# A change to a kernel

A Trainium2 kernel in raw Bass. Each change is traced through the code before it is run; then its result is given, and at the end why.

## The inputs

From the reference program:

~~~python
D_MODEL = 1024
BATCH = 1
SEQ = 256
DEPTH = 2
N_HEADS = 16
N_KV_GROUPS = 2
HEADS_PER_GROUP = N_HEADS // N_KV_GROUPS
HEAD_DIM = 64
N_KV_PARTS = 6
N_BRANCH = 3
L_CMP = 32
STRIDE_CMP = 16
L_SLC = 64
N_SEL = 16
WINDOW = 512
Q_CHUNK = 64
CONV_WIDTH = 31
FFN_HIDDEN = -(-(8 * D_MODEL) // (3 * 256)) * 256
EPS = 1e-6
NEG = -1e30
FORCE = 1e9
DEPTH_2 = 1
N_MEM = 256
D_MIX = D_MODEL
ML_HEADS = 4
ML_DH = D_MIX // 2 // ML_HEADS
ML_W = ML_HEADS * ML_DH
ML_CHUNK = 64
CONV_W = 4
FX_HEADS = 8
FX_DH = (D_MIX - ML_W) // FX_HEADS
FX_W = FX_HEADS * FX_DH
Q_BLOCK = 128
X_HEADS = 4
X_DH = D_MODEL // X_HEADS
D_FF = 4 * D_MODEL
IN_SIZES = (2 * ML_W, ML_W, ML_W, ML_HEADS, ML_HEADS, FX_W, FX_W, FX_W, FX_HEADS)
IN_COLS = 4 * ML_W + 2 * ML_HEADS + 3 * FX_W + FX_HEADS
_drawn_inputs = setup_inputs
def setup_inputs(seed=0):
    out = dict(first_inputs(seed))
    for name, value in second_inputs(seed + 1).items():
        if name != "x":
            out[name + "_2"] = value
    return out
def setup_inputs(seed=0):
    import zlib
    import numpy as np
    out = dict(_drawn_inputs(seed))
    spreads = {}
    factors = {'a_ln_b': 3.12,
     'cmp_pos_k': 8.0,
     'b_norm': 4.921,
     'ml_conv_b_2': 8.0,
     'ml_b_i_2': 64.0,
     'ml_b_f_2': 34.936,
     'fx_b_f_2': 26.168,
     'ln_x_2': 5.077,
     'ln_mem_2': 3.583}
    for name, (base, spread) in spreads.items():
        noise = np.random.default_rng([zlib.crc32(name.encode()), seed]).standard_normal(out[name].shape)
        drawn = base * np.exp(spread * noise) if base else spread * noise
        out[name] = __import__('jax').numpy.asarray(drawn.astype(out[name].dtype))
    for name, factor in factors.items():
        out[name] = (out[name] * factor).astype(out[name].dtype)
    return out
~~~

## The kernel

This version passes the check below. Parts that the changes do not touch are left out, as marked.

~~~python
from contextlib import ExitStack
import concourse.bass as bass
from concourse import mybir
F32 = mybir.dt.float32
F32R = mybir.dt.float32r
ACT = mybir.ActivationFunctionType
ALU = mybir.AluOpType
AX = mybir.AxisListType
P = 128
S, D = 256, 1024
TT = S // P
KT = D // P
EPS = 1e-6
NEG = -1e30
TAPS, TAPS2 = 31, 4
# ... lines 16 to 18 left out
HEADS, GROUPS, DH = 16, 2, 64
NCMP = 15
MLH, MLD = 4, 128
FXH = 8
XH = 4
# ... lines 24 to 26 left out
TAPG = 8
# ... lines 28 to 32 left out
CONV, FFN0, NSA, FFN1, MID, IN2, MEM, CROSS, FF, LAST = range(10)
def build_kernel(nc, a, out):
    col, n = {}, 0
    for name, rows in VECS:
        col[name] = n
# ... lines 38 to 40 left out
    with ctx:
        def sb(name, shape, dt=F32):
# ... lines 43 to 45 left out
        def sem(name):
            return ctx.enter_context(nc.semaphore(name))
# ... lines 48 to 54 left out
        actf = act[:, :]
        PAD = TAPS - 1
        u = sb("u", [P, KT, PAD + S])
        v = sb("v", [P, KT, S])
        vf = v[:, :, :].rearrange("p a b -> p (a b)")
        qT = sb("qT", [P, KT, S])
        qTf = qT[:, :, :].rearrange("p a b -> p (a b)")
        gain_row = sb("gain_row", [P, D])
        gain_ml = sb("gain_ml", [P, MLH * MLD])
        ident = sb("ident", [P, P])
        ones = sb("ones", [P, P])
        mean_w = sb("mean_w", [P, P])
        vecT = sb("vecT", [P, P])
        tapT = sb("tapT", [P, KT, TAPS + TAPS2])
# ... lines 69 to 73 left out
        nhalf = sb("nhalf", [P, 8])
        posT = sb("posT", [P, 2, 32])
        soft = sb("soft", [P, 2, 800])
        softf = soft[:, :, :].rearrange("p a b -> p (a b)")
        pt = sb("pt", [P, 2, 1024])
        ptf = pt[:, :, :].rearrange("p a b -> p (a b)")
        ssq = sb("ssq", [P, 20])
        msq = sb("msq", [P, 20])
        root_diag = sb("root_diag", [P, TT, P])
        rstd = sb("rstd", [P, 20])
        gates = sb("gates", [P, TT, 48])
        phi2 = sb("phi2", [P, 2, DH])
# ... lines 86 to 94 left out
        gate_bias = sb("gate_bias", [FXH, 3])
# ... lines 96 to 105 stand in the diff
        BIAS = 416
        biases = actf[:, 0:HEADS * BIAS].rearrange("p (h c) -> p h c", c=BIAS)
        k2 = vf[:, 0:1024].rearrange("p (g b k) -> p g b k", g=GROUPS, b=2)
        vtok = vf[:, 1024:1536].rearrange("p (t b c) -> p t b c", t=TT, b=2)
        memk = actf[:, 0:2048].rearrange("p (f m) -> p f m", m=S)
# ... lines 111 to 120 left out
        NSA_PIECES = [slice(256, 271), slice(0, 128), slice(128, 256),
                      slice(272, 287), slice(288, 544), slice(544, 800)]
        raw_loaded = [sem(f"raw_loaded{i}") for i in range(RAWS)]
        split_hi = sem("split_hi")
        split_lo = sem("split_lo")
# ... lines 126 to 131 stand in the diff
        gains_loaded = sem("gains_loaded")
# ... lines 133 to 136 left out
        conv_link = sem("conv_link")
        conv_dve = sem("conv_dve")
        silu_hi = sem("silu_hi")
        silu_lo = sem("silu_lo")
# ... lines 141 to 143 left out
        pool_step = sem("pool_step")
        consts_built = sem("consts_built")
        bias_built = sem("bias_built")
        h_ready = sem("h_ready")
        ss_ready = sem("ss_ready")
        ms_ready = sem("ms_ready")
        rstd_ready = sem("rstd_ready")
# ... lines 151 to 155 left out
        pre_turned = sem("pre_turned")
        pre_copied = sem("pre_copied")
# ... lines 158 to 160 left out
        diag_built = sem("diag_built")
        diag_used = sem("diag_used")
        conv_out = sem("conv_out")
# ... lines 164 to 169 stand in the diff
        silu_ready = sem("silu_ready")
        pads_zero = sem("pads_zero")
# ... lines 172 to 211 left out
        chunks, chunk_of, freed, is_split, used_cols = [], {}, [], [], []
# ... lines 213 to 222 left out
        def wide(stage, w, start, width, by=None):
# ... lines 224 to 294 left out
            def through(c):
                while at[0] <= min(c, len(chunks) - 1):
                    if is_split[at[0]]:
                        emit(at[0], nth[at[0]])
                    at[0] += 1
# ... lines 300 to 319 left out
            return [(t, c) for c in range(2) for t in range(TT)]
# ... lines 321 to 338 stand in the diff
                sp.dma_start(h[:, t, :], a["x"][0].rearrange("(t p) n -> p t n", p=P)[:, t, :]
                             ).then_inc(x_loaded[t], 16)
            for c, parts in enumerate(chunks):
                if c >= RAWS:
                    last = c - RAWS
                    if is_split[last]:
                        sp.wait_ge(split_lo, nth[last] + 1)
                    else:
# ... lines 347 to 352 stand in the diff
                             scaled[:, t, :]).then_inc(out_stored, 16)
# ... lines 354 to 363 stand in the diff
            nc.gpsimd.memset(valid[:, :], 1.0).then_inc(pool_step, 1)
            nc.gpsimd.memset(ones[:, :], 1.0).then_inc(pool_step, 1)
            nc.gpsimd.iota(dist8[:, 0:P], pattern=[[8, P]], base=0, channel_multiplier=-8,
                           allow_small_or_imprecise_dtypes=True).then_inc(pool_step, 1)
            nc.gpsimd.iota(dist8[:, P:3 * P], pattern=[[8, 2 * P]], base=-8 * P, channel_multiplier=-8,
                           allow_small_or_imprecise_dtypes=True).then_inc(pool_step, 1)
# ... lines 370 to 377 stand in the diff
            for m in (dist8, causal):
# ... lines 379 to 381 left out
            mask(causalT[:, 0:2 * P], [[1, 2 * P]], 0, -1)
# ... lines 383 to 399 stand in the diff
                slope = 2.0 ** (-8.0 * (i + 1) / HEADS)
# ... lines 401 to 407 left out
            nc.gpsimd.tensor_scalar(den[:, 4, :], den[:, 3, :], 1.0 / MLD, EPS, ALU.mult,
                                    ALU.add).then_inc(ml_ms, 1)
            pool.wait_ge(ml_ms, 1)
            nc.gpsimd.tensor_tensor(den[:, 5, :], den[:, 4, :], nhalf[:, :], ALU.pow).then_inc(ml_rstd, 1)
            for k in (CROSS, FF, LAST):
                root(k)
        @block.scalar
# ... lines 415 to 430 stand in the diff
                    sc.wait_ge(*freed[of_split[m - SPLITS]])
# ... lines 432 to 435 left out
            def squares(k, src, ready, between=None):
                idx = turning.index(k) if k in turning else None
                def diagonal(t):
                    if idx:
                        sc.wait_ge(turned, 4 * idx)
                    sc.wait_ge(rstd_ready, TT * k + t + 1)
                    nc.scalar.activation(root_diag[:, t, :], ident[:, :], ACT.Copy,
                                         scale=rstd[:, TT * k + t:TT * k + t + 1]).then_inc(root_diag_ready, 1)
                for t in range(TT):
                    ready(t)
                    nc.scalar.activation(scaled[:, t, :], src[:, t, :], ACT.Square, scale=D ** -0.5,
                                         accum_out=ssq[:, TT * k + t:TT * k + t + 1]).then_inc(ss_ready, 1)
# ... lines 448 to 468 left out
            sc.wait_ge(consts_built, 1)
            squares(CONV, h, lambda t: sc.wait_ge(x_loaded[t], 16))
# ... lines 471 to 483 stand in the diff
            for ft in range(KT):
# ... lines 485 to 487 left out
                    sc.wait_ge(glu_done, ft - 3)
# ... lines 489 to 505 stand in the diff
                                     ACT.Square).then_inc(squared, 1)
# ... lines 507 to 513 stand in the diff
                                     ).then_inc(silu_ready, 1)
            def ffn_act(which):
                stage = f"ffn{which}"
                for ft in range(FT):
# ... lines 518 to 520 left out
                    nc.scalar.activation(softf[:, b], bank[ft % 4][:, 0:S], ACT.Silu).then_inc(gate_act, 1)
# ... lines 522 to 553 left out
            def nsa_exp(i):
                s = soft[:, i % 2, :]
                sc.wait_ge(shifted, i + 1)
                for n, piece in enumerate(NSA_PIECES):
                    x = nc.scalar.activation(s[:, piece], s[:, piece], ACT.Exp, scale=-1.0,
                                             bias=nmax[:, i % 2, n:n + 1], accum_out=rsum[:, i % 2, n:n + 1])
                x.then_inc(exp_done, 1)
            def nsa_evac(i):
                sc.wait_ge(p_turned, i + 1)
                if i >= 2:
                    sc.wait_ge(pv_done, i - 1)
                nc.scalar.activation(pt[:, i % 2, 384:768], bank[5][:, 0:384], ACT.Copy)
                nc.scalar.activation(pt[0:NCMP, i % 2, 768 + P:1024], bank[5][0:NCMP, 384:512],
                                     ACT.Copy).then_inc(pt_act, 1)
            def out_hi(pv, dst, src):
# ... lines 569 to 579 stand in the diff
            sc.wait_ge(shifted, HEADS)
# ... lines 581 to 587 left out
            sc.dma_start(gain_row[:, :], a["ln_f_2"].rearrange("(a n) -> a n", a=1)
                         .broadcast_to([P, D])).then_inc(last_gain_loaded, 16)
# ... lines 590 to 627 left out
            for i in range(MLH):
# ... lines 629 to 631 left out
                nc.scalar.activation(w[:, S:3 * P], w[:, S:3 * P], ACT.Exp,
                                     bias=rcol[:, 1, i:i + 1]).then_inc(ml_exp, 1)
            sc.wait_ge(ml_copied, MLH + 1)
            nc.scalar.activation(mlsq, num[:, :, 0:MLD], ACT.Square).then_inc(act_link, 1)
            def fx_exp(i):
                n, s = HEADS + i, soft[:, i % 2, :]
                sc.wait_ge(shifted, n + 1)
                nc.scalar.activation(s[:, 0:P], s[:, 0:P], ACT.Exp, scale=-1.0, bias=nmax[:, i % 2, 0:1],
                                     accum_out=rsum[:, i % 2, 0:1])
                nc.scalar.activation(s[:, P:3 * P], s[:, P:3 * P], ACT.Exp, scale=-1.0,
                                     bias=nmax[:, i % 2, 1:2],
                                     accum_out=rsum[:, i % 2, 1:2]).then_inc(exp_done, 1)
            def fx_evac(i):
                n = HEADS + i
                sc.wait_ge(p_turned, n + 1)
                if i < 2:
                    sc.wait_ge(ml_num, MLH)
                else:
                    sc.wait_ge(pv_done, n - 1)
# ... lines 651 to 660 stand in the diff
            for t in range(TT):
                sc.wait_ge(ml_turned, t + 1)
                nc.scalar.activation(xn[0][:, 0:MLH, tok(t)], bank[4 + t][:, :].rearrange("p (h c) -> p h c", h=MLH),
# ... lines 664 to 671 left out
            def x_exp(i):
                n = HEADS + FXH + i
                sc.wait_ge(shifted, n + 1)
                for t in range(TT):
                    x = nc.scalar.activation(soft[:, i % 2, S * t:S * t + S], bank[4 + i % 2][:, S * t:S * t + S],
                                             ACT.Exp, scale=XSCALE, bias=nmax[:, i % 2, 2 + t:3 + t],
                                             accum_out=rsum[:, i % 2, t:t + 1])
                x.then_inc(exp_done, 1)
# ... lines 680 to 684 left out
                nc.scalar.activation(pt[:, i % 2, 0:512], bank[6 + i % 2][:, :], ACT.Copy).then_inc(pt_act, 1)
# ... lines 686 to 695 stand in the diff
            h_squares(FF)
# ... lines 697 to 710 left out
        def _(ve):
            links = [0]
            def link(x):
                links[0] += 1
                x.then_inc(dve_link, 1)
                ve.wait_ge(dve_link, links[0])
# ... lines 717 to 734 left out
            def add(k):
                last = last_before(k)
                through(last + 1)
                for n, (t, c) in enumerate(ends(k)):
                    ve.wait_ge(acc_done, 4 * residuals.index(k) + n + 1)
                    part = h[:, t, 512 * c:512 * c + 512]
                    x = nc.vector.tensor_tensor(part, part, bank[4 + 2 * t + c][:, :], ALU.add)
                    if c == 1:
                        x.then_inc(h_ready, 1)
            nc.vector.memset(gate_bias[:, :], 0.0).then_inc(pads_zero, 1)
# ... lines 745 to 756 stand in the diff
                through(chunk_of["pw1"][ft] + 2)
                ve.wait_ge(gate_act, ft + 1)
                b = col["a_pw1_b"] + ft
                nc.vector.scalar_tensor_tensor(
# ... lines 761 to 775 stand in the diff
                        if j == 0:
# ... lines 777 to 787 stand in the diff
            for j in range(2):
# ... lines 789 to 801 stand in the diff
                part = (slice(None), slice(2 * g, 2 * g + 2))
                nc.vector.tensor_copy(xn[0][part], v[part]).then_inc(silu_hi, 1)
                ve.wait_ge(silu_hi, g + 1)
                less_hi(xn[1][part], v[part], xn[0][part]).then_inc(silu_lo, 1)
# ... lines 806 to 845 left out
            def nsa_shift(i):
                ve.wait_ge(score_done, i + 1)
                ve.wait_ge(bias_built, i + 1)
                if i >= 2:
                    ve.wait_ge(p_turned, i - 1)
                for n, piece in enumerate(NSA_PIECES):
                    t, branch = n // 3, n % 3
                    if branch == 0:
                        src, bias = bank[i % 2][:, piece], biases[:, i, 3 * P + 16 * t:3 * P + 16 * t + NCMP]
                    elif t == 0:
                        src, bias = bank[i % 2][:, piece], biases[:, i, 0:P]
                    else:
                        src, bias = bank[2 + i % 2][:, S * (branch - 1):S * branch], biases[:, i, P:3 * P]
                    x = nc.vector.tensor_tensor_reduce(out=soft[:, i % 2, piece], in0=src, in1=bias,
                                                       scale=-DH ** -0.5, scalar=3e38, op0=ALU.add, op1=ALU.min,
                                                       accum_out=nmax[:, i % 2, n:n + 1])
                x.then_inc(shifted, 1)
            def nsa_weigh(i):
                ve.wait_ge(exp_done, i + 1)
                b = i % 2
                link(nc.vector.reciprocal(rcol[:, 0, 0:6], rsum[:, b, :]))
                link(nc.vector.tensor_tensor(coef[:, b, :].rearrange("p (t n) -> p t n", t=TT),
                                             rcol[:, 0, 0:6].rearrange("p (t n) -> p t n", t=TT),
                                             gate_of[:, :, :, i], ALU.mult))
                for n, piece in enumerate(NSA_PIECES):
                    x = nc.vector.tensor_scalar(soft[:, b, piece], soft[:, b, piece], coef[:, b, n:n + 1],
                                                None, ALU.mult)
                x.then_inc(weighed, 1)
            def nsa_evac(i):
                ve.wait_ge(p_turned, i + 1)
                if i >= 2:
                    ve.wait_ge(pv_done, i - 1)
                nc.vector.tensor_copy(pt[:, i % 2, 0:384], bank[4][:, 0:384])
                nc.vector.tensor_copy(pt[0:NCMP, i % 2, 768:768 + P], bank[4][0:NCMP, 384:512]).then_inc(pt_dve, 1)
            def nsa_out(ft):
# ... lines 881 to 892 stand in the diff
            norm(FFN1)
            glu(1)
            add(MID)
            through(last_before(MID) + 2)
            ve.wait_ge(gains_loaded, 32)
            for t in range(TT):
                ve.wait_ge(rstd_ready, TT * MID + t + 1)
# ... lines 900 to 905 left out
            for group in range(2):
                through(chunk_of["ml_qk"][2 * group + 1] + 2)
                ve.wait_ge(in2_act, 2 * group + 2)
                for j in range(TAPS2):
                    for f in range(4):
                        ft = 4 * group + f
                        src = u[:, ft, PAD - TAPS2 + 1 + j:PAD - TAPS2 + 1 + j + S]
# ... lines 913 to 1011 left out
            def fx_shift(i):
                n = HEADS + i
                ve.wait_ge(score_done, n + 1)
                if i >= 2:
                    ve.wait_ge(p_turned, n - 1)
                s, b = soft[:, i % 2, :], bank[2 * (i % 2)]
                nc.vector.tensor_tensor_reduce(out=s[:, 0:P], in0=b[:, 0:P], in1=causal[:, 0:P],
                                               scale=-DH ** -0.5, scalar=3e38, op0=ALU.add, op1=ALU.min,
                                               accum_out=nmax[:, i % 2, 0:1])
                nc.vector.tensor_tensor_reduce(out=s[:, P:3 * P], in0=b[:, P:3 * P], in1=causal[:, P:3 * P],
                                               scale=-DH ** -0.5, scalar=3e38, op0=ALU.add, op1=ALU.min,
                                               accum_out=nmax[:, i % 2, 1:2]).then_inc(shifted, 1)
            def row_weigh(n, i, pieces):
                ve.wait_ge(exp_done, n + 1)
                link(nc.vector.reciprocal(coef[:, i % 2, 0:2], rsum[:, i % 2, 0:2]))
                for t, piece in enumerate(pieces):
                    x = nc.vector.tensor_scalar(soft[:, i % 2, piece], soft[:, i % 2, piece],
                                                coef[:, i % 2, t:t + 1], None, ALU.mult)
                x.then_inc(weighed, 1)
# ... lines 1031 to 1041 stand in the diff
                    ve.wait_ge(act_link, 4)
                    nc.vector.tensor_reduce(den[:, 3, :], mlsq, AX.X, ALU.add).then_inc(ml_sq, 1)
# ... lines 1044 to 1052 left out
            for t in range(TT):
                ve.wait_ge(o_hi, HEADS // 2 + FXH // 2 + t + 1)
                less_hi(xn[1][:, 0:MLH, tok(t)], bank[4 + t][:, :].rearrange("p (h c) -> p h c", h=MLH),
                        xn[0][:, 0:MLH, tok(t)]).then_inc(ml_ready, 1)
            norm(CROSS)
            through(chunk_of["xo"][2])
            def x_shift(i):
                ve.wait_ge(score_done, HEADS + FXH + i + 1)
                link(nc.vector.tensor_reduce(nmax[:, i % 2, 0:2], bank[4 + i % 2][:, :]
                                             .rearrange("p (t m) -> p t m", t=TT), AX.X, ALU.max, negate=True))
                nc.vector.tensor_scalar(nmax[:, i % 2, 2:4], nmax[:, i % 2, 0:2], XSCALE, None,
                                        ALU.mult).then_inc(shifted, 1)
            def x_out(i):
# ... lines 1066 to 1076 stand in the diff
            norm(FF)
            for g in range(D_FF // S):
                through(chunk_of["ff_in"][g] + 2)
                n, b = UP0["ff"] + g, slice(512 * (g % 4), 512 * (g % 4) + 512)
# ... lines 1081 to 1090 left out
            for t in range(TT):
                ve.wait_ge(rstd_ready, TT * LAST + t + 1)
# ... lines 1093 to 1096 left out
        def _(te):
            mm = nc.tensor.matmul
# ... lines 1099 to 1108 left out
            def used(c, x):
# ... lines 1110 to 1114 left out
            def part(pair, *index):
                return [x[index] for x in pair]
            ALL = slice(None)
            def turn(k, src=h):
                idx = turning.index(k)
                for t in range(TT):
                    te.wait_ge(root_diag_ready, TT * idx + t + 1)
                    for kt in range(KT):
                        x = mm(bank[kt // 2][:, S * (kt % 2) + P * t:S * (kt % 2) + P * t + P],
                               src[:, t, P * kt:P * kt + P], root_diag[:, t, :], start=True, stop=True)
                        if t == TT - 1 and kt % 2:
                            x.then_inc(turned, 1)
            def features(dst, w, c0, ready=None):
                for kt in range(KT):
                    if ready is not None and kt % 2 == 0:
                        te.wait_ge(xn_ready, ready + kt // 2 + 1)
# ... lines 1131 to 1138 stand in the diff
            def feature_pair(stage, n, b, before=None, ready=None):
                c, w = weights(stage, n, KT)
# ... lines 1141 to 1145 left out
            def by_token(stage, n, b0, b1, each=None):
                for half in range(2):
# ... lines 1148 to 1152 left out
                    if not (half and each):
                        used(c, x)
            def residual_product(stage, bias=False, ready=None):
# ... lines 1156 to 1169 stand in the diff
                            used(c, x)
            def down(stage, g, count, ready):
                c, w = weights(stage, g, 2)
                te.wait_ge(ffa_ready, ready)
                for t in range(TT):
                    for half in range(2):
                        for q in range(2):
                            kt = 2 * g + q
                            x = mm3(bank[4 + 2 * t + half][:, :], part(ffa, ALL, kt % 4, tok(t)),
                                    part(w, ALL, q, slice(512 * half, 512 * half + 512)),
                                    kt == 0, kt == count - 1)
                        if kt == count - 1:
                            x.then_inc(acc_done, 1)
# ... lines 1183 to 1232 stand in the diff
                for g in range(FC + 1):
# ... lines 1234 to 1250 left out
            for b in range(2):
                c, w = weights("phi", b, 1)
                w = w[:, :].rearrange("p (l e) -> p l e", e=DH)
                for g in range(GROUPS):
                    half = slice(DH * g, DH * g + DH)
# ... lines 1256 to 1495 left out
~~~

## The check

Each version is built for the chip and then run in the instruction-level simulator with its race detector on. The run must end, and the outputs must be finite and agree with the reference within bounds. A version can fail by a data race, a semaphore race, a deadlock, NaN or inf, wrong values, a read of memory that it has not written, or a refusal by the build. The simulator fills memory that was never written with NaN and refuses most reads of bytes that still belong to an earlier tile. The race detector takes semaphore waits and drains, with what follows from them, as order. Queue order serves between TensorE's matmuls and transposes, except in the row-tile case below; on another engine it does not order a compute instruction's write after an earlier compute instruction's read, whatever the distance. It also counts as data races, when nothing orders them, two engines on one PSUM bank and 32-partition quadrant, reads included; two matmuls from different row tiles of one tiling mode into one bank and quadrant; and two Pool instructions in which different Q7 cores both read or both write the same 16 partitions, the cores being counted from each operand's start partition. A wait on an engine's compute instruction covers its earlier compute instructions. Most reads of SBUF or PSUM bytes last written under another tensor's name are refused, padding included.

## Change 1, to the kernel above

~~~diff
--- before.py
+++ after.py
@@ -96,10 +96,12 @@
         gtok = sb("gtok", [P, TT, 16])
         bank = [ctx.enter_context(nc.psum_tensor(f"bank{i}", [P, 512], F32)) for i in range(8)]
         vecs = ptf[:, 0:P]
-        taps = softf[0:TAPS + TAPS2, 0:D]
+        taps = vf[0:TAPS + TAPS2, 0:D]
         pos = ptf[0:32, 256:512]
         pw2_row = qT[0:1, 0:4, :].rearrange("p a b -> p (a b)")
-        CONV_DVE = 5
+        CONV_DVE, SHARED, SHARED_TAPS = 4, 4, 16
+        pe_taps = {ft: list(range(SHARED_TAPS if ft == SHARED else 0, TAPS)) for ft in range(CONV_DVE, KT)}
+        groups = [(ft, js[i:i + TAPG]) for ft, js in pe_taps.items() for i in range(0, len(js), TAPG)]
         NDIAG = 7
         diag = actf[:, 0:NDIAG * TAPG * P].rearrange("p (g t c) -> p g t c", t=TAPG, c=P)
         window = softf[:, 0:2 * 32 * NCMP].rearrange("p (b l n) -> p b l n", b=2, l=32)
@@ -126,6 +128,7 @@
         slots_used = sem("slots_used")
         x_loaded = [sem("x_loaded0"), sem("x_loaded1")]
         vecs_loaded = sem("vecs_loaded")
+        taps_loaded = sem("taps_loaded")
         vecs_loaded_pool = sem("vecs_loaded_pool")
         small_loaded = sem("small_loaded")
         mem_loaded = sem("mem_loaded")
@@ -164,6 +167,7 @@
         stat_done = sem("stat_done")
         centred = sem("centred")
         squared = sem("squared")
+        squares_summed = sem("squares_summed")
         std_ready = sem("std_ready")
         rstd_row = sem("rstd_row")
         normed = sem("normed")
@@ -321,18 +325,18 @@
         def tok(t):
             return slice(P * t, P * t + P)
         block = ctx.enter_context(nc.Block())
-        loads = []
+        vec_loads, tap_loads = [], []
         for name, rows in VECS:
             s = a[name]
-            loads.append((vecs[col[name]:col[name] + rows, :],
-                          s.rearrange("(k p) -> k p", p=P) if len(s.shape) == 1 else
-                          s.rearrange("a (k p) -> (a k) p", p=P)))
-        loads.append((taps[0:TAPS, :], a["a_dw_w"][0]))
-        loads.append((taps[TAPS:TAPS + TAPS2, :], a["ml_conv_w_2"][0]))
+            vec_loads.append((vecs[col[name]:col[name] + rows, :],
+                              s.rearrange("(k p) -> k p", p=P) if len(s.shape) == 1 else
+                              s.rearrange("a (k p) -> (a k) p", p=P)))
+        tap_loads.append((taps[0:TAPS, :], a["a_dw_w"][0]))
+        tap_loads.append((taps[TAPS:TAPS + TAPS2, :], a["ml_conv_w_2"][0]))
         for b, name in enumerate(("cmp_pos_k", "cmp_pos_v")):
             for g in range(2):
-                loads.append((pos[:, P * b + DH * g:P * b + DH * g + DH], a[name]))
-        pool_loads, act_loads = loads[0::2], loads[1::2]
+                tap_loads.append((pos[:, P * b + DH * g:P * b + DH * g + DH], a[name]))
+        pool_loads, act_loads = vec_loads[0:4], vec_loads[4:]
         @block.sync
         def _(sp):
             for t in range(TT):
@@ -347,6 +351,9 @@
                         sp.wait_ge(*freed[last])
                 for place, src in parts:
                     sp.dma_start(place(raw[c % RAWS]), src).then_inc(raw_loaded[c % RAWS], 16)
+                if c == 0:
+                    for dst, src in tap_loads:
+                        sp.dma_start(dst, src).then_inc(taps_loaded, 16)
             for t in range(TT):
                 sp.wait_ge(out_ready, t + 1)
                 sp.dma_start(out[0].rearrange("(t p) n -> p t n", p=P)[:, t, :],
@@ -354,10 +361,23 @@
             sp.wait_ge(out_stored, 32)
         @block.gpsimd
         def _(pool):
+            nc.gpsimd.memset(ident[:, :], 0.0).then_inc(pool_step, 1)
+            nc.gpsimd.memset(nhalf[:, :], -0.5).then_inc(pool_step, 1)
+            pool.wait_ge(pool_step, 2)
+            nc.gpsimd.affine_select(out=ident[:, :], in_=ident[:, :], compare_op=ALU.not_equal, fill=1.0,
+                                    base=0, pattern=[[-1, P]], channel_multiplier=1).then_inc(consts_built, 1)
             for dst, src in pool_loads:
                 pool.dma_start(dst, src).then_inc(vecs_loaded_pool, 16)
-            nc.gpsimd.memset(ident[:, :], 0.0).then_inc(pool_step, 1)
-            nc.gpsimd.memset(nhalf[:, :], -0.5).then_inc(pool_step, 1)
+            def root(k):
+                for t in range(TT):
+                    c = TT * k + t
+                    pool.wait_ge(ss_ready, c + 1)
+                    nc.gpsimd.tensor_scalar(msq[:, c:c + 1], ssq[:, c:c + 1], EPS, None,
+                                            ALU.add).then_inc(ms_ready, 1)
+                    pool.wait_ge(ms_ready, c + 1)
+                    nc.gpsimd.tensor_tensor(rstd[:, c:c + 1], msq[:, c:c + 1], nhalf[:, 0:1],
+                                            ALU.pow).then_inc(rstd_ready, 1)
+            root(CONV)
             nc.gpsimd.memset(mean_w[:, :], 1.0 / D).then_inc(pool_step, 1)
             nc.gpsimd.memset(causal[:, :], 0.0).then_inc(pool_step, 1)
             nc.gpsimd.memset(causalT[:, :], 0.0).then_inc(pool_step, 1)
@@ -370,8 +390,6 @@
             nc.gpsimd.iota(dist8c[:, :, :], pattern=[[-8 * P, 2], [128, 16]], base=8 * 31,
                            channel_multiplier=-8, allow_small_or_imprecise_dtypes=True).then_inc(pool_step, 1)
             pool.wait_ge(pool_step, 10)
-            nc.gpsimd.affine_select(out=ident[:, :], in_=ident[:, :], compare_op=ALU.not_equal, fill=1.0,
-                                    base=0, pattern=[[-1, P]], channel_multiplier=1).then_inc(consts_built, 1)
             def mask(m, pattern, base, step):
                 nc.gpsimd.affine_select(out=m, in_=m, compare_op=ALU.is_ge, fill=NEG, base=base,
                                         pattern=pattern, channel_multiplier=step).then_inc(consts_built, 1)
@@ -383,17 +401,7 @@
             mask(causalT[:, 2 * P:3 * P], [[1, P]], 0, -1)
             nc.gpsimd.affine_select(out=valid[:, :], in_=valid[:, :], compare_op=ALU.is_ge, fill=0.0,
                                     base=-31, pattern=[[0, 1]], channel_multiplier=1).then_inc(consts_built, 1)
-            def root(k):
-                for t in range(TT):
-                    c = TT * k + t
-                    pool.wait_ge(ss_ready, c + 1)
-                    nc.gpsimd.tensor_scalar(msq[:, c:c + 1], ssq[:, c:c + 1], EPS, None,
-                                            ALU.add).then_inc(ms_ready, 1)
-                    pool.wait_ge(ms_ready, c + 1)
-                    nc.gpsimd.tensor_tensor(rstd[:, c:c + 1], msq[:, c:c + 1], nhalf[:, 0:1],
-                                            ALU.pow).then_inc(rstd_ready, 1)
-            for k in (CONV, FFN0):
-                root(k)
+            root(FFN0)
             pool.wait_ge(h_ready, h_count(FFN0, 1))
             pool.wait_ge(consts_built, 9)
             for i in range(HEADS):
@@ -415,16 +423,6 @@
         def _(sc):
             for dst, src in act_loads:
                 sc.dma_start(dst, src).then_inc(vecs_loaded, 16)
-            for b, name in enumerate(("phi_k_w2", "phi_v_w2")):
-                for g in range(2):
-                    sc.dma_start(phi2[DH * g:DH * g + DH, b, :], a[name]).then_inc(small_loaded, 16)
-            sc.dma_start(pw2_row, a["a_pw2_b"]).then_inc(small_loaded, 16)
-            sc.wait_ge(pads_zero, 1)
-            for b, (name, m) in enumerate((("fx_b_f_2", FXH), ("ml_b_f_2", MLH), ("ml_b_i_2", MLH))):
-                sc.dma_start(gate_bias[0:m, b:b + 1], a[name].rearrange("a n -> n a")).then_inc(small_loaded, 16)
-            sc.dma_start(gain_row[:, :], a["final_norm"].rearrange("(a n) -> a n", a=1)
-                         .broadcast_to([P, D])).then_inc(gains_loaded, 16)
-            sc.dma_start(gain_ml[:, :], a["ml_norm_2"].broadcast_to([P, MLH * MLD])).then_inc(gains_loaded, 16)
             def split(c, m):
                 sc.wait_ge(raw_loaded[c % RAWS], loads_through(c))
                 if m >= SPLITS:
@@ -471,13 +469,21 @@
             through(0)
             sc.wait_ge(pre_copied, 1)
             take_hi(CONV)
-            sc.wait_ge(pre_copied, 3)
+            for b, name in enumerate(("phi_k_w2", "phi_v_w2")):
+                for g in range(2):
+                    sc.dma_start(phi2[DH * g:DH * g + DH, b, :], a[name]).then_inc(small_loaded, 16)
+            sc.dma_start(pw2_row, a["a_pw2_b"]).then_inc(small_loaded, 16)
+            sc.wait_ge(pads_zero, 1)
+            for b, (name, m) in enumerate((("fx_b_f_2", FXH), ("ml_b_f_2", MLH), ("ml_b_i_2", MLH))):
+                sc.dma_start(gate_bias[0:m, b:b + 1], a[name].rearrange("a n -> n a")).then_inc(small_loaded, 16)
+            sc.dma_start(gain_row[:, :], a["final_norm"].rearrange("(a n) -> a n", a=1)
+                         .broadcast_to([P, D])).then_inc(gains_loaded, 16)
+            sc.dma_start(gain_ml[:, :], a["ml_norm_2"].broadcast_to([P, MLH * MLD])).then_inc(gains_loaded, 16)
             def diagonals(g):
-                ft, m = CONV_DVE + g // 4, min(TAPG, TAPS - TAPG * (g % 4))
+                ft, js = groups[g]
                 if g >= NDIAG:
                     sc.wait_ge(diag_used, g - NDIAG + 1)
-                for q in range(m):
-                    j = TAPG * (g % 4) + q
+                for q, j in enumerate(js):
                     x = nc.scalar.activation(diag[:, g % NDIAG, q, :], ident[:, :], ACT.Copy,
                                              scale=tapT[:, ft, j:j + 1])
                 x.then_inc(diag_built, 1)
@@ -489,17 +495,22 @@
                 nc.scalar.activation(softf[:, S * (ft % 4):S * (ft % 4) + S], bank[ft % 4][:, S:2 * S], ACT.Sigmoid,
                                      bias=vecT[:, col["a_pw1_b"] + 8 + ft:col["a_pw1_b"] + 9 + ft]
                                      ).then_inc(gate_act, 1)
+                if ft == 0:
+                    sc.wait_ge(pre_copied, 3)
                 if ft < NDIAG:
                     diagonals(ft)
             through(chunk_of["pw2"][2])
+            built = NDIAG
             for ft in range(CONV_DVE, KT):
-                n = ft - CONV_DVE
-                for g in range(NDIAG, 4 * (KT - CONV_DVE)):
-                    if (g - NDIAG) // 4 == n:
-                        diagonals(g)
-                sc.wait_ge(diag_used, 4 * (n + 1))
-                nc.scalar.activation(v[:, ft, :], bank[4 + n][:, 0:S], ACT.Identity,
-                                     bias=vecT[:, col["a_dw_b"] + ft:col["a_dw_b"] + ft + 1]).then_inc(conv_out, 1)
+                used = max(g for g in range(len(groups)) if groups[g][0] == ft) + 1
+                while built < min(used + NDIAG, len(groups)):
+                    diagonals(built)
+                    built += 1
+                if ft != SHARED:
+                    sc.wait_ge(diag_used, used)
+                    nc.scalar.activation(v[:, ft, :], bank[ft][:, 0:S], ACT.Identity,
+                                         bias=vecT[:, col["a_dw_b"] + ft:col["a_dw_b"] + ft + 1]
+                                         ).then_inc(conv_out, 1)
             for j in range(2):
                 sc.wait_ge(centred, j + 1)
                 nc.scalar.activation(actf[:, D * j:D * j + D], vf[:, D * j:D * j + D],
@@ -507,7 +518,7 @@
             sc.wait_ge(rstd_row, 1)
             nc.scalar.activation(softf[:, 0:S], softf[:, 0:S], ACT.Sqrt).then_inc(std_ready, 1)
             for ft in range(KT):
-                sc.wait_ge(normed, ft // 4 + 1)
+                sc.wait_ge(normed, ft // 2 + 1)
                 nc.scalar.activation(v[:, ft, :], v[:, ft, :], ACT.Silu,
                                      bias=vecT[:, col["a_ln_b"] + ft:col["a_ln_b"] + ft + 1],
                                      scale=vecT[:, col["a_ln_g"] + ft:col["a_ln_g"] + ft + 1]
@@ -569,11 +580,11 @@
                 sc.wait_ge(pv_done, pv)
                 nc.scalar.activation(dst, src, ACT.Copy).then_inc(o_hi, 1)
             nsa_exp(0)
-            through(chunk_of["gates"][0] + 3)
+            nsa_exp(1)
             for i in range(HEADS):
-                if i + 1 < HEADS:
-                    nsa_exp(i + 1)
                 nsa_evac(i)
+                if i + 2 < HEADS:
+                    nsa_exp(i + 2)
                 if i % 2 == 0 and i:
                     out_hi(i, xn[0][:, i // 2 - 1, :], bank[6 + (i // 2 - 1) % 2][:, 0:S])
             out_hi(HEADS, xn[0][:, HEADS // 2 - 1, :], bank[7][:, 0:S])
@@ -651,10 +662,11 @@
                 nc.scalar.activation(pt[:, i % 2, 0:3 * P], bank[6 + i % 2][:, 0:3 * P],
                                      ACT.Copy).then_inc(pt_act, 1)
             fx_exp(0)
+            fx_exp(1)
             for i in range(FXH):
-                if i + 1 < FXH:
-                    fx_exp(i + 1)
                 fx_evac(i)
+                if i + 2 < FXH:
+                    fx_exp(i + 2)
                 if i % 2 == 0 and i:
                     out_hi(HEADS + i, xn[0][:, 3 + i // 2, :], bank[1 + 2 * ((i // 2 - 1) % 2)][:, 0:S])
             out_hi(HEADS + FXH, xn[0][:, KT - 1, :], bank[3][:, 0:S])
@@ -686,10 +698,11 @@
             def x_out_hi(i):
                 out_hi(HEADS + FXH + i + 1, xn[0][:, 2 * i:2 * i + 2, :].rearrange("p f t -> p (f t)"), bank[i][:, :])
             x_exp(0)
+            x_exp(1)
             for i in range(XH):
-                if i + 1 < XH:
-                    x_exp(i + 1)
                 x_evac(i)
+                if i + 2 < XH:
+                    x_exp(i + 2)
                 if i:
                     x_out_hi(i - 1)
             x_out_hi(XH - 1)
@@ -745,12 +758,7 @@
             nc.vector.memset(u[:, :, 0:PAD], 0.0).then_inc(pads_zero, 1)
             ve.wait_ge(pre_turned, 1)
             nc.vector.tensor_copy(vecT[:, :], bank[4][:, 0:P]).then_inc(pre_copied, 1)
-            ve.wait_ge(pre_turned, 2)
-            nc.vector.tensor_copy(tapT[:, :, :].rearrange("p k c -> p (k c)"),
-                                  bank[5][:, 0:KT * (TAPS + TAPS2)]).then_inc(pre_copied, 1)
-            ve.wait_ge(pre_turned, 3)
-            nc.vector.tensor_copy(posT[:, :, :].rearrange("p b l -> p (b l)"), bank[6][:, 0:64]).then_inc(pre_copied, 1)
-            ve.wait_ge(pre_copied, 3)
+            ve.wait_ge(pre_copied, 1)
             through(0)
             take(CONV)
             def glu_pw1(ft):
@@ -761,15 +769,23 @@
                     out=u[:, ft, PAD:PAD + S], in0=bank[ft % 4][:, 0:S], scalar=vecT[:, b:b + 1],
                     in1=softf[:, S * (ft % 4):S * (ft % 4) + S], op0=ALU.add, op1=ALU.mult).then_inc(glu_done, 1)
             glu_pw1(0)
+            ve.wait_ge(pre_turned, 2)
+            nc.vector.tensor_copy(tapT[:, :, :].rearrange("p k c -> p (k c)"),
+                                  bank[5][:, 0:KT * (TAPS + TAPS2)]).then_inc(pre_copied, 1)
+            ve.wait_ge(pre_turned, 3)
+            nc.vector.tensor_copy(posT[:, :, :].rearrange("p b l -> p (b l)"), bank[6][:, 0:64]).then_inc(pre_copied, 1)
             glu_pw1(1)
+            ve.wait_ge(pre_copied, 3)
             tasks = [lambda ft=ft: glu_pw1(ft) for ft in range(2, KT)]
             tasks += [lambda j=j: through(chunk_of["pw2"][j]) for j in range(3)]
             ve.wait_ge(glu_done, 2)
-            taps_before = 0
-            for fts in ((0, 1), (2, 3), (4,)):
+            taps_done, tap_done = 0, {}
+            for fts in ((0, 1), (2, 3, SHARED)):
                 for j in range(TAPS):
                     if j % 4 == 3 and tasks:
                         tasks.pop(0)()
+                    if SHARED in fts and j == SHARED_TAPS:
+                        fts = fts[:-1]
                     for f, ft in enumerate(fts):
                         tap, dst, src = tapT[:, ft, j:j + 1], v[:, ft, :], u[:, ft, j:j + S]
                         b = col["a_dw_b"] + ft
@@ -777,11 +793,19 @@
                             ve.wait_ge(glu_done, ft + 1)
                             x = nc.vector.tensor_scalar(dst, src, tap, vecT[:, b:b + 1], ALU.mult, ALU.add)
                         else:
-                            ve.wait_ge(conv_link, taps_before + len(fts) * (j - 1) + f + 1)
+                            ve.wait_ge(conv_link, tap_done[ft])
                             x = nc.vector.scalar_tensor_tensor(out=dst, in0=src, scalar=tap, in1=dst,
                                                                op0=ALU.mult, op1=ALU.add)
-                        x.then_inc(conv_dve if j == TAPS - 1 else conv_link, 1)
-                taps_before += len(fts) * (TAPS - 1)
+                        if j == TAPS - 1:
+                            x.then_inc(conv_dve, 1)
+                        else:
+                            taps_done += 1
+                            tap_done[ft] = taps_done
+                            x.then_inc(conv_link, 1)
+            ve.wait_ge(diag_used, 1 + max(g for g in range(len(groups)) if groups[g][0] == SHARED))
+            ve.wait_ge(conv_link, tap_done[SHARED])
+            nc.vector.tensor_tensor(v[:, SHARED, :], v[:, SHARED, :], bank[SHARED][:, 0:S],
+                                    ALU.add).then_inc(conv_dve, 1)
             for task in tasks:
                 task()
             ve.wait_ge(stat_done, 1)
@@ -789,13 +813,17 @@
                 part = v[:, 4 * j:4 * j + 4, :]
                 nc.vector.tensor_tensor(part, part, bank[0][:, 0:S].unsqueeze(1).broadcast_to([P, 4, S]),
                                         ALU.subtract).then_inc(centred, 1)
+            ve.wait_ge(squared, 2)
+            for width in (4 * S, 2 * S):
+                link(nc.vector.tensor_tensor(actf[:, 0:width], actf[:, 0:width], actf[:, width:2 * width], ALU.add))
+            nc.vector.tensor_tensor(actf[:, 0:S], actf[:, 0:S], actf[:, S:2 * S], ALU.add).then_inc(squares_summed, 1)
             ve.wait_ge(stat_done, 2)
             nc.vector.tensor_scalar(softf[:, 0:S], bank[1][:, 0:S], EPS, None, ALU.add).then_inc(rstd_row, 1)
             ve.wait_ge(std_ready, 1)
             link(nc.vector.reciprocal(softf[:, S:2 * S], softf[:, 0:S]))
-            for j in range(2):
-                part = v[:, 4 * j:4 * j + 4, :]
-                nc.vector.tensor_tensor(part, part, softf[:, S:2 * S].unsqueeze(1).broadcast_to([P, 4, S]),
+            for j in range(4):
+                part = v[:, 2 * j:2 * j + 2, :]
+                nc.vector.tensor_tensor(part, part, softf[:, S:2 * S].unsqueeze(1).broadcast_to([P, 2, S]),
                                         ALU.mult).then_inc(normed, 1)
             for g in range(4):
                 ve.wait_ge(silu_ready, 2 * g + 2)
@@ -881,12 +909,14 @@
                 ve.wait_ge(o_hi, ft + 1)
                 less_hi(xn[1][:, ft, :], bank[6 + ft % 2][:, 0:S], xn[0][:, ft, :]).then_inc(o_ready, 1)
             nsa_shift(0)
-            through(chunk_of["gates"][0] + 3)
+            nsa_shift(1)
+            nsa_weigh(0)
             for i in range(HEADS):
+                nsa_evac(i)
                 if i + 1 < HEADS:
-                    nsa_shift(i + 1)
-                nsa_weigh(i)
-                nsa_evac(i)
+                    nsa_weigh(i + 1)
+                if i + 2 < HEADS:
+                    nsa_shift(i + 2)
                 if i % 2 and i > 1:
                     nsa_out(i // 2 - 1)
             nsa_out(HEADS // 2 - 1)
@@ -1031,11 +1061,16 @@
             def fx_out(j):
                 ve.wait_ge(o_hi, HEADS // 2 + j + 1)
                 less_hi(xn[1][:, 4 + j, :], bank[1 + 2 * (j % 2)][:, 0:S], xn[0][:, 4 + j, :]).then_inc(o_ready, 1)
+            def fx_weigh(i):
+                row_weigh(HEADS + i, i, (slice(0, P), slice(P, 3 * P)))
             fx_shift(0)
+            fx_shift(1)
+            fx_weigh(0)
             for i in range(FXH):
                 if i + 1 < FXH:
-                    fx_shift(i + 1)
-                row_weigh(HEADS + i, i, (slice(0, P), slice(P, 3 * P)))
+                    fx_weigh(i + 1)
+                if i + 2 < FXH:
+                    fx_shift(i + 2)
                 if i % 2 and i > 1:
                     fx_out(i // 2 - 1)
                 if i == 1:
@@ -1066,11 +1101,16 @@
                 ve.wait_ge(o_hi, HEADS // 2 + FXH // 2 + TT + i + 1)
                 less_hi(xn[1][:, 2 * i:2 * i + 2, :].rearrange("p f t -> p (f t)"), bank[i][:, :],
                         xn[0][:, 2 * i:2 * i + 2, :].rearrange("p f t -> p (f t)")).then_inc(o_ready, 1)
+            def x_weigh(i):
+                row_weigh(HEADS + FXH + i, i, (slice(0, S), slice(S, 2 * S)))
             x_shift(0)
+            x_shift(1)
+            x_weigh(0)
             for i in range(XH):
                 if i + 1 < XH:
-                    x_shift(i + 1)
-                row_weigh(HEADS + FXH + i, i, (slice(0, S), slice(S, 2 * S)))
+                    x_weigh(i + 1)
+                if i + 2 < XH:
+                    x_shift(i + 2)
                 if i:
                     x_out(i - 1)
             x_out(XH - 1)
@@ -1131,8 +1171,10 @@
                     x = mm3(dst, part(w, ALL, kt, slice(c0, c0 + P)), part(xn, ALL, kt, ALL),
                             kt == 0, kt == KT - 1)
                 return x
-            def tokens(dst, w, cols, t, k0=0, k1=KT, first=True):
+            def tokens(dst, w, cols, t, k0=0, k1=KT, first=True, ready=None):
                 for kt in range(k0, k1):
+                    if ready:
+                        te.wait_ge(*ready(kt))
                     x = mm3(dst, part(xn, ALL, kt, tok(t)), part(w, ALL, kt - k0, cols),
                             kt == 0 and first, kt == KT - 1)
                 return x
@@ -1156,14 +1198,13 @@
                 for col_half in range(2):
                     for half in range(2):
                         c, w = weights(stage, 2 * col_half + half, 4)
-                        if col_half == 0 and ready:
-                            te.wait_ge(*ready[half])
                         for t in range(TT):
                             dst = bank[4 + 2 * t + col_half][:, :]
                             if bias and half == 0:
                                 mm(dst, ones[0:1, :], pw2_row[0:1, 512 * col_half:512 * col_half + 512],
                                    start=True, stop=False)
-                            x = tokens(dst, w, ALL, t, 4 * half, 4 * half + 4, first=not bias)
+                            x = tokens(dst, w, ALL, t, 4 * half, 4 * half + 4, first=not bias,
+                                       ready=ready if col_half == 0 and t == 0 else None)
                             if half:
                                 x.then_inc(acc_done, 1)
                         if half == 0:
@@ -1183,50 +1224,50 @@
                 if 2 * g + 2 < count:
                     used(c, x)
             te.wait_ge(consts_built, 1)
-            turn(CONV)
             te.wait_ge(vecs_loaded, 16 * len(act_loads))
             te.wait_ge(vecs_loaded_pool, 16 * len(pool_loads))
             nc.tensor.transpose(bank[4][:, 0:P], vecs, ident[:, :]).then_inc(pre_turned, 1)
-            m = TAPS + TAPS2
-            for k in range(KT):
-                x = nc.tensor.transpose(bank[5][:, m * k:m * k + m], taps[:, P * k:P * k + P], ident[0:m, 0:m])
-            x.then_inc(pre_turned, 1)
-            for b in range(2):
-                x = nc.tensor.transpose(bank[6][:, 32 * b:32 * b + 32], pos[:, P * b:P * b + P], ident[0:32, 0:32])
-            x.then_inc(pre_turned, 1)
+            turn(CONV)
+            def turn_taps():
+                te.wait_ge(taps_loaded, 16 * len(tap_loads))
+                m = TAPS + TAPS2
+                for k in range(KT):
+                    x = nc.tensor.transpose(bank[5][:, m * k:m * k + m], taps[:, P * k:P * k + P], ident[0:m, 0:m])
+                x.then_inc(pre_turned, 1)
+                for b in range(2):
+                    x = nc.tensor.transpose(bank[6][:, 32 * b:32 * b + 32], pos[:, P * b:P * b + P], ident[0:32, 0:32])
+                x.then_inc(pre_turned, 1)
             for ft in range(KT):
                 feature_pair("pw1", ft, ft % 4, (glu_done, ft - 3) if ft >= 4 else None,
                              xn_before[CONV] if ft == 0 else None)
+                if ft == 0:
+                    turn_taps()
             def mean(ft, dst, src, stage):
                 x = mm(dst, mean_w[:, :], src, start=ft == 0, stop=ft == KT - 1)
                 if ft == KT - 1:
                     x.then_inc(stat_done, 1)
-            for ft in range(CONV_DVE, KT):
-                n = ft - CONV_DVE
+            te.wait_ge(pads_zero, 2)
+            te.wait_ge(consts_built, 9)
+            for g, (ft, js) in enumerate(groups):
                 te.wait_ge(glu_done, ft + 1)
-                te.wait_ge(pads_zero, 2)
-                for j in range(TAPS):
-                    g = 4 * n + j // TAPG
-                    if j % TAPG == 0:
-                        te.wait_ge(diag_built, g + 1)
-                    x = mm(bank[4 + n][:, 0:S], diag[:, g % NDIAG, j % TAPG, :], u[:, ft, j:j + S],
-                           start=j == 0, stop=j == TAPS - 1)
-                    if j % TAPG == TAPG - 1 or j == TAPS - 1:
-                        x.then_inc(diag_used, 1)
+                te.wait_ge(diag_built, g + 1)
+                for q, j in enumerate(js):
+                    x = mm(bank[ft][:, 0:S], diag[:, g % NDIAG, q, :], u[:, ft, j:j + S],
+                           start=j == pe_taps[ft][0], stop=j == TAPS - 1)
+                x.then_inc(diag_used, 1)
             te.wait_ge(glu_done, KT)
-            for n in range(KT - CONV_DVE):
-                te.wait_ge(conv_out, n + 1)
-                mm(bank[0][:, 0:S], mean_w[:, :], v[:, CONV_DVE + n, :], start=n == 0, stop=False)
-            for ft in range(CONV_DVE):
-                te.wait_ge(conv_dve, ft + 1)
-                x = mm(bank[0][:, 0:S], mean_w[:, :], v[:, ft, :], start=False, stop=ft == CONV_DVE - 1)
+            order = list(range(SHARED + 1, KT)) + list(range(SHARED + 1))
+            for n, ft in enumerate(order):
+                if ft > SHARED:
+                    te.wait_ge(conv_out, ft - SHARED)
+                else:
+                    te.wait_ge(conv_dve, ft + 1)
+                x = mm(bank[0][:, 0:S], mean_w[:, :], v[:, ft, :], start=n == 0, stop=n == KT - 1)
             x.then_inc(stat_done, 1)
-            for ft in range(KT):
-                te.wait_ge(squared, ft // 4 + 1)
-                x = mm(bank[1][:, 0:S], mean_w[:, :], actf[:, S * ft:S * ft + S], start=ft == 0, stop=ft == KT - 1)
-            x.then_inc(stat_done, 1)
+            te.wait_ge(squares_summed, 1)
+            mm(bank[1][:, 0:S], mean_w[:, :], actf[:, 0:S], start=True, stop=True).then_inc(stat_done, 1)
             te.wait_ge(small_loaded, 16 * 8)
-            residual_product("pw2", bias=True, ready=[(silu_lo, 2), (silu_lo, 4)])
+            residual_product("pw2", bias=True, ready=lambda kt: (silu_lo, kt // 2 + 1))
             def ffn(k, which):
                 stage = f"ffn{which}"
                 turn(k)
~~~

### Trace

1. Inventory, in diff order.
- Aliases: `taps` moves from `softf` to `vf`; `CONV_DVE` 5→4; `SHARED`, `pe_taps`, `groups` are new.
- Semaphores `taps_loaded` and `squares_summed` are new.
- Load lists are split; SP issues `tap_loads` after chunk 0.
- Pool: `ident` and `nhalf` come first, then `root(CONV)`, then the other constants.
- ACT: small loads move, diagonals follow `groups`, the `normed` wait is finer, and the three attention loops are reordered. One `through` is dropped.
- DVE: tap copies move, conv is shared for ft 4, squares are folded, `normed` counts four, loops are reordered, and one `through` is dropped.
- PE: `vecs` is turned first, `turn_taps` follows pw1 ft 0, conv goes into `bank[ft]`, and `ready` is a function.

2. Do the new Pool waits match? Memsets of `ident` and `nhalf` make `pool_step` 2, the wait takes 2, and `affine_select` gives `consts_built` 1. The wait for 10 then sees ident, nhalf, mean_w, causal, causalT, valid, ones and three iotas: 10. `root(CONV)` reads `nhalf` after the wait for 2. It depends on ACT's squares, which need `consts_built` 1 and `x_loaded`, the second one also `rstd_ready` 1 from the first step of `root(CONV)`. No cycle. PE now reads `mean_w` after `te.wait_ge(consts_built, 9)`, the count Pool itself already waits for.

3. Who writes `taps` in `v` before PE reads it? SP sends six DMAs (two taps, four pos), each adding 16. PE waits `16 * len(tap_loads)` = 96, the full total, so partial completions cannot satisfy it. The first conv write to `v[:, 0, :]` is on DVE after `ve.wait_ge(pre_turned, 2)` and 3, so PE's reads are finished. Partitions 0:35 and columns 0:1024 fit inside v's 2048. The name is `v` on both sides.

4. Can the moved tap turn deadlock? PE does pw1 ft 0, then `turn_taps`. ACT sends `gate_act` 1 before waiting `pre_copied` 3. DVE runs `glu_pw1(0)` on `gate_act` 1, then copies taps and pos: `pre_copied` 2, 3. DVE's `through(chunk_of["pw1"][0] + 2)` needs ACT's hi splits that far before ACT blocks. ACT's matching lines 485 to 487 are left out, so this stays unconfirmed.

5. Bank reuse: `turn(CONV)` uses banks 0 to 3, vecs bank 4, taps bank 5, pos bank 6. Conv writes bank 4 first after `glu_done` 5, sent by DVE after all three copies. DVE's `vecT` reads follow the wait on `pre_copied` 1. ACT's sigmoid into `softf` no longer overlies taps, and its diagonals read `tapT` after `pre_copied` 3. The conv taps on DVE read `tapT` after its own wait for 3.

6. Groups: ft 4 has taps 16..30, giving 8+7 = 2 groups; ft 5, 6, 7 have 4 each, total 14. ACT builds 0..6 in the pw1 loop. For ft 4, `used` = 2 and groups 7, 8 wait `diag_used` 1, 2. For ft 5, `used` = 6, groups 9..12 wait 3..6, then `v[:, 5]` is written. For ft 6, `used` = 10 and group 13 waits 7. For ft 7, `used` = 14. PE waits `diag_built` g+1 and needs no later ACT step, so the ring advances. Start falls on tap 16 for ft 4 and tap 0 otherwise; stop on 30.

7. DVE conv: the first pass covers ft 0, 1, with 30 linked taps each (60). In the second pass j 0..15 run for 2, 3, 4; at j=16 `fts = fts[:-1]` drops ft 4, and `SHARED in fts` is false afterwards. `tap_done[4]` was set at j=15. Each wait takes the recorded count of that feature tile's last tap, so none reads early. Is the bias doubled? Only DVE's j==0 adds it for ft 4, and ACT skips SHARED. The final add waits `diag_used` 2 and `tap_done[SHARED]`, with one PSUM input, legal on Vector. `conv_dve` gives 0→1, 1→2, 2→3, 3→4, 4→5, which PE's `ft + 1` expects. `conv_out` gives three, for 5, 6, 7. Tasks number 9 and the pops 14, so every glu and the first three pw2 splits are issued before the add.

8. Statistics: PE order is 5, 6, 7, 0..4, start at n=0, stop at n=7. ACT writes `actf[:, 0:2048]`; DVE waits `squared` 2 and folds 1024, 512, 256 with links between. That sums eight tiles, and `mean_w` of 1/D finishes the mean. Old diagonal readers on PE precede `stat_done` 1, hence `centred`. PE waits `squares_summed`. The later multiply into `v` follows `squared` 2, so ACT's reads are covered.

9. `normed`: four increments, ACT waits ft//2+1 = 1,1,2,2,3,3,4,4. Correct. `ready(kt)` yields `silu_lo` 1..4 for kt pairs, matching the DVE loop over g. The t=1 products follow on the same queue. Other callers of `residual_product` lie in left-out lines; whether any passes a list is not visible.

10. Moved ACT loads: 4+1+3 = 8, equal to `16 * 8`. `gate_bias` still follows `pads_zero` 1. `gains_loaded` still gets 32. `pw2_row` in qT is read only after the `small_loaded` wait.

11. Attention, ACT order: old was exp0, exp1, evac0, exp2, evac1; the new one is the same except `out_hi` falls after exp(i+2). DVE goes s0, s1, w0, e0, w1, s2, e1, w2, s3. Is soft slot 0 overwritten early? s2 waits `p_turned` 1, covering PE's read. Is `rsum` overwritten early? exp2 waits `shifted` 3, after w0. `coef[b]`: w2 waits `exp_done` 3, which follows s2, which follows w0. `rcol` is linked each time.

12. Could `nsa_out` make a cycle? At DVE i=3: e3, w4, s5, then out 0 needing `o_hi` 1. ACT at i=2: evac2, exp4 (`shifted` 5, from DVE i=2), then `out_hi`. s5 needs score 5; PE's loop is left out, but a prefetch of one head puts score 5 before pv 4, the first that could need bank 6 again. No cycle shows. fx follows the same pattern with output banks 1 and 3.

13. Cross loop: `x_shift` has no `p_turned` wait. s2 writes `nmax[:, 0, 2:4]`, read by exp0; w0's `exp_done` wait precedes it. Slots `nmax[:, 0, 0:2]` are covered by the link in s1. exp2 writes soft slot 0 after ACT's evac0, which by the surrounding pattern waits `p_turned`; that relative order is unchanged. x_out at i=1 waits behind s3, whose score uses bank 5, apart from output bank 0.

14. Dropped `through(chunk_of["gates"][0] + 3)` on both engines: `through` keeps a running index, so a later call catches up, and `add` on DVE calls `through(last + 1)`. Both sides drop it together. A chunk wanted by PE inside the loop would block, but the attention scores use activations; ACT's later call is left out.

15. Weighing: no printed line gives a race, wrong value or cycle. The riskiest access is the conv write over the taps in `v`, closed by `ve.wait_ge(pre_turned, 2)`; next is the shared add, closed by the waits on `diag_used` 2 and `tap_done[SHARED]`. Residual doubt is a deadlock through unseen split calls. The forecast is a pass.

Verdict before the run: it passes the check (chance of passing: 79 in 100).

### Result

The version passed the check.

## Why change 1 passed

A near version failed with a data race:

~~~text
RaceCondition: Single-core race (core 0)
READ(mean_w) without proper synchronization with prior op WRITE(mean_w) which is Pool instruction #17, but this READ is only synchronized with Pool instructions through #16.
Prior Instruction I-454 :  PL Memset out=[dt.float32@mean_w_set:[[128, 128], [1, 128]]] mode=Const constant=981467136  update:S[pool_step]++1
Current Instruction I-4445 :  PE Matmult wait:S[conv_out]>=1 out=[dt.float32@bank0_set:[[512, 128], [1, 256]]] in=[dt.float32@v_set+1280:[[2048, 128], [1, 256]], dt.float32@mean_w_set:[[128, 128], [1, 128]]] start_tensor_calc=True stop_tensor_calc=False tile_size=(128, 128) tile_position=(0, 0) 
~~~

From that version to this one:

~~~diff
--- before.py
+++ after.py
@@ -1248,4 +1248,5 @@
                     x.then_inc(stat_done, 1)
             te.wait_ge(pads_zero, 2)
+            te.wait_ge(consts_built, 9)
             for g, (ft, js) in enumerate(groups):
                 te.wait_ge(glu_done, ft + 1)
~~~

The change moves the Pool constants other than `ident` and `nhalf` after `root(CONV)`, with `ident` built first. In the kernel before, the first `consts_built` increment came after `pool.wait_ge(pool_step, 10)`, so PE's `te.wait_ge(consts_built, 1)` also covered the memset of `mean_w`. Now that increment fires before `mean_w` is written.

The near version had no further PE wait on these constants before this read. Its message names the pair: the Pool memset I-454 of `mean_w`, and PE matmul I-4445, the first statistic product on `v_set+1280` (feature tile 5). PE was ordered with Pool only through #16, while the memset is #17. The matmul's own wait, `conv_out` >= 1, comes from ACT, and nothing on that path waits for the memset.

The added `te.wait_ge(consts_built, 9)` closes it. Every increment above 1 is issued by Pool after its wait for `pool_step` 10, and `mean_w` is one of those ten. The same wait covers `ones`, which the biased pw2 product reads later.

The deciding rule is the check's own: semaphore waits give order, and a wait on an engine's compute instruction covers that engine's earlier compute instructions. An increment issued before a write does not cover it.

On a chip. No chip run of this version is shown, and a pass in the simulator leaves that open.

The trace in hindsight. The forecast was right. Step 2 decided it: it counts ten `pool_step` increments and places PE's `mean_w` read after `consts_built` 9. It does not say that the old wait for 1 lost its cover, and step 15 ranks the taps in `v` and the shared add as riskier.



Recounted and holding: 96 for `taps_loaded`, 14 groups, 9 tasks against 14 pops, and 8 small loads.

Steps 4, 12, 13 and 14 rested partly on left-out lines or a guess: the split calls, the PE head order, `x_evac`'s wait and what the scores read. The pass settles that no deadlock or race shows there in the simulator.

To carry over. When a reorder makes a constants semaphore fire its first increment earlier, list every constant that the old count covered, and find for each reader a wait on an increment issued after that constant's write.
